# A change to a kernel

A Trainium2 kernel in Tile. Each change is traced through the code before it is run; then its result is given, and at the end why.

## The inputs

From the reference program:

~~~python
D_MODEL = 1024
BATCH = 1
SEQ = 256
DEPTH = 2
CHUNK = 64
N_MIXERS = 2
N_CONV_LAYERS = (DEPTH + 1) // 2
N_MLA_LAYERS = DEPTH // 2
D_FF = 2816
FFN_RES_WEIGHT = 0.5
CONV_WIDTH = 31
N_HEADS = 8
QK_NOPE = 128
QK_ROPE = 64
V_HEAD = 128
Q_LORA = 512
KV_LORA = 256
ROPE_THETA = 10000.0
Q_BLOCK = 128
RMS_EPS = 1e-6
POS_OFFSET_MAX = 65536
kernel_name = "hybrid_conformer_conv_mla_macaron"
_drawn_inputs = setup_inputs
def setup_inputs(seed: int = 0) -> dict:
    key = jax.random.key(seed)
    ks = jax.random.split(key, 24)
    f32 = jnp.float32
    def w(k, shape, fan_in):
        return jax.random.normal(k, shape, f32) * (fan_in ** -0.5)
    def gain(k, shape):
        return 1.0 + 0.02 * jax.random.normal(k, shape, f32)
    x = jax.random.normal(ks[0], (BATCH, SEQ, D_MODEL), f32)
    offset = jax.random.randint(ks[1], (BATCH, 1), 0, POS_OFFSET_MAX, dtype=jnp.int32)
    positions = offset + jnp.arange(SEQ, dtype=jnp.int32)[None, :]
    return {
        "x": x,
        "positions": positions,
        "ffn_norm1": gain(ks[2], (DEPTH, D_MODEL)),
        "ffn1_w1": w(ks[3], (DEPTH, D_MODEL, D_FF), D_MODEL),
        "ffn1_w3": w(ks[4], (DEPTH, D_MODEL, D_FF), D_MODEL),
        "ffn1_w2": w(ks[5], (DEPTH, D_FF, D_MODEL), D_FF),
        "mix_norm": gain(ks[6], (DEPTH, D_MODEL)),
        "ffn_norm2": gain(ks[7], (DEPTH, D_MODEL)),
        "ffn2_w1": w(ks[8], (DEPTH, D_MODEL, D_FF), D_MODEL),
        "ffn2_w3": w(ks[9], (DEPTH, D_MODEL, D_FF), D_MODEL),
        "ffn2_w2": w(ks[10], (DEPTH, D_FF, D_MODEL), D_FF),
        "conv_w_pw1": w(ks[11], (N_CONV_LAYERS, D_MODEL, 2 * D_MODEL), D_MODEL),
        "conv_w_dw": w(ks[12], (N_CONV_LAYERS, CONV_WIDTH, D_MODEL), CONV_WIDTH),
        "conv_norm": gain(ks[13], (N_CONV_LAYERS, D_MODEL)),
        "conv_w_pw2": w(ks[14], (N_CONV_LAYERS, D_MODEL, D_MODEL), D_MODEL),
        "mla_w_a": w(ks[15], (N_MLA_LAYERS, D_MODEL, Q_LORA + KV_LORA + QK_ROPE), D_MODEL),
        "mla_q_norm": gain(ks[16], (N_MLA_LAYERS, Q_LORA)),
        "mla_kv_norm": gain(ks[17], (N_MLA_LAYERS, KV_LORA)),
        "mla_w_uq": w(ks[18], (N_MLA_LAYERS, Q_LORA, N_HEADS, QK_NOPE + QK_ROPE), Q_LORA),
        "mla_w_ukv": w(ks[19], (N_MLA_LAYERS, KV_LORA, N_HEADS, QK_NOPE + V_HEAD), KV_LORA),
        "mla_w_o": w(ks[20], (N_MLA_LAYERS, N_HEADS * V_HEAD, D_MODEL), N_HEADS * V_HEAD),
        "final_norm": gain(ks[21], (D_MODEL,)),
    }
def setup_inputs(seed=0):
    import zlib
    import numpy as np
    out = dict(_drawn_inputs(seed))
    spreads = {}
    factors = {'ffn_norm1': 4.755,
     'mix_norm': 4.206,
     'ffn_norm2': 5.764,
     'conv_norm': 3.963,
     'mla_q_norm': 8.0,
     'mla_kv_norm': 8.0,
     'final_norm': 2.762}
    for name, (base, spread) in spreads.items():
        noise = np.random.default_rng([zlib.crc32(name.encode()), seed]).standard_normal(out[name].shape)
        drawn = base * np.exp(spread * noise) if base else spread * noise
        out[name] = __import__('jax').numpy.asarray(drawn.astype(out[name].dtype))
    for name, factor in factors.items():
        out[name] = (out[name] * factor).astype(out[name].dtype)
    return out
~~~

## The kernel

This version passes the check below. Parts that the changes do not touch are left out, as marked.

~~~python
import math
from contextlib import ExitStack
import numpy as np
import concourse.bass as bass
import concourse.tile as tile
from concourse import mybir
from concourse.masks import make_identity
from concourse._compat import with_exitstack
F32 = mybir.dt.float32
F32R = mybir.dt.float32r
BF16 = mybir.dt.bfloat16
I32 = mybir.dt.int32
AF = mybir.ActivationFunctionType
ALU = mybir.AluOpType
AX = mybir.AxisListType
P = 128
D = 1024
S = 256
NT = S // P
KT = D // P
DFF = 2816
NF = DFF // P
HB = 2048
CHUNK = 64
TAPS = 31
PAD = TAPS - 1
H = 8
NOPE = 128
ROPE = 64
VH = 128
QL = 512
KVL = 256
THETA = 10000.0
EPS = 1e-6
RAW_BUFS = 4
W_BUFS = 4
WARM = 23
PIECES = 2
BEHIND = 6
FAST = (0, 2, 4, 6, 8)
CONV_DVE = ((0, 0, 22, 0), (0, 0, 31, 1), (2, 0, 31, 2), (3, 22, 31, 2), (5, 0, 31, 2), (7, 0, 25, None))
CONV_POOL = ((0, 22, 31, 0), (1, 0, 31, 0), (1, 0, 31, 1), (3, 0, 22, 2), (6, 0, 25, None))
CONV_PE = ((6, 25, 31), (7, 25, 31))
CONV_FIRST = (0, 1)
CONV_LAST = (6, 7)
CONV_QUAD = 4
PH = 4
QO = 9
QT = S // PH
CONV_ORDER = (0, 2, 1, 3, 4, 5, 6, 7)
CONV_PLAIN = 4
SCALE = float((NOPE + ROPE) ** -0.5)
GCOL = {}
# ... lines 54 to 58 left out
NG = _n
def _parts(x, n, bits):
    out = []
    for _ in range(n):
        e = math.frexp(x)[1] - bits
        p = math.floor(x * 2.0 ** -e) * 2.0 ** e
        out.append(p)
        x -= p
    return out + [x]
@with_exitstack
def trunk(ctx: ExitStack, tc: tile.TileContext, x, xt, pos, invf, gains, gfin, wdw, wq,
          f1w13, f1w2, f2w13, f2w2, cw1, cw2, wa, wuq, wukv, wo, out):
    nc = tc.nc
    const = ctx.enter_context(tc.tile_pool(name="const", bufs=1))
    rawp = ctx.enter_context(tc.tile_pool(name="raw", bufs=RAW_BUFS))
    wp = ctx.enter_context(tc.tile_pool(name="w", bufs=W_BUFS))
    xp = ctx.enter_context(tc.tile_pool(name="x", bufs=1))
    tmp = ctx.enter_context(tc.tile_pool(name="tmp", bufs=2))
    small = ctx.enter_context(tc.tile_pool(name="small", bufs=4))
    dram = ctx.enter_context(tc.tile_pool(name="dram", bufs=1, space=bass.MemoryType.DRAM))
    ps = ctx.enter_context(tc.tile_pool(name="ps", bufs=1, space=bass.MemoryType.PSUM))
    n_uid = [0]
    def uid(s):
        n_uid[0] += 1
        return f"{s}_{n_uid[0]}"
    BANKS = {"A": 4, "B": 3, "C": 1}
    def bank(tag, name):
        return ps.tile([P, 512], F32, tag=tag, name=uid(name), bufs=BANKS[tag])
# ... lines 87 to 108 left out
    def order(ins, first):
        tc.add_manual_dep(ins.ins, first.name, mybir.DependencyInfo(
            mybir.DependencyClass.NoSync, mybir.DependencyReason.DATA), reason="order")
    def behind(ins):
        for first in ahead_of.get(ins.ins.engine, [])[-BEHIND:]:
            order(ins, first)
    def load(src, pieces=1):
        if isinstance(src, tuple) and src[0] == "fast":
            return load_fast(src[1])
        if isinstance(src, tuple):
            raw = rawp.tile([P, HB], F32, tag="raw", name=uid("raw"))
# ... lines 120 to 122 left out
        raw = rawp.tile([P, HB], F32, tag="raw", name=uid("raw"))
        hi = wp.tile([P, HB], F32R, tag="hi", name=uid("hi"))
        lo = wp.tile([P, HB], F32R, tag="lo", name=uid("lo"))
# ... lines 126 to 134 left out
    def load_fast(src):
        raw = rawp.tile([P, HB], F32, tag="raw", name=uid("raw"))
        sums = rawp.tile([P, HB], F32, tag="raw", name=uid("sums"))
# ... lines 138 to 144 left out
        for x, cols in ((raw, ((0, 512), (1024, 2048))), (sums, ((0, 1024), (1024, 2048)))):
            hi = wp.tile([P, HB], F32R, tag="hi", name=uid("hi"))
            lo = wp.tile([P, HB], F32R, tag="lo", name=uid("lo"))
# ... lines 148 to 152 left out
    def urgent(f):
        def g(*args, **kw):
            traced = nc.cur_bb.bb.instructions
            n = len(traced)
            with tc.high_priority():
                r = f(*args, **kw)
            last = {ins.engine: ins for ins in traced[n:]}
            for engine, ins in last.items():
                ahead_of.setdefault(engine, []).append(ins)
            return r
        return g
    def slots(b):
        return 2 if isinstance(blocks[b], tuple) and blocks[b][0] == "fast" else 1
    def load_ahead(ahead=W_BUFS - 2):
        b = n_used[0]
        while b < len(blocks) and slots(b) <= ahead:
            ahead -= slots(b)
            b += 1
        load_to(b)
    def load_to(last):
        while len(loaded) < last:
            loaded.append(load(blocks[len(loaded)], PIECES))
    def weights(n=1, more=True, ahead=W_BUFS - 2):
        out = []
        for _ in range(n):
            n_used[0] += 1
            if more:
                load_ahead(ahead)
            else:
                load_ahead(0)
            out.append(loaded[n_used[0] - 1])
        return out
    G = const.tile([P, NG], F32, name="G")
    h = [const.tile([P, D], F32, name=f"h{tb}") for tb in range(NT)]
    nc.scalar.dma_start(G, gains)
    xraw = rawp.tile([P, HB], F32, tag="raw", name="xraw")
    xk = xraw.rearrange("p (k t) -> p k t", t=S)
    nc.scalar.dma_start(xk[:, 1:2], xt[:, 1:2])
    first_raw = [rawp.tile([P, HB], F32, tag="raw", name=uid("raw")) for _ in range(2)]
    first_dma = []
    def fetch(to, src):
        dma = nc.sync.dma_start(to, src)
        if first_dma:
            order(dma, first_dma[-1].ins)
        first_dma.append(dma)
# ... lines 198 to 205 left out
    ident = const.tile([P, P], F32, name="ident")
    make_identity(nc, ident)
    neghalf = const.tile([P, 1], F32, name="neghalf")
    nc.gpsimd.memset(neghalf, -0.5)
    nc.scalar.activation(const.tile([P, 1], F32, name="silu"), neghalf, AF.Silu)
    still = const.tile([P, 256], BF16, name="still")
    nc.vector.memset(still, 0.0)
    def keep_warm(n, tag="C", after=None):
        b = bank(tag, "warm")
        for _ in range(n):
            mm = nc.tensor.matmul(b[:, :256], still[:, :P], still, start=True, stop=True)
            if after is not None:
                order(mm, after.ins)
    keep_warm(WARM)
    def mm3(o, ah, al, bh, bl, start, stop, after=()):
        mm = nc.tensor.matmul(o, ah, bl, start=start, stop=False)
        for a in after:
            order(mm, a.ins)
        nc.tensor.matmul(o, ah, bh, start=False, stop=False)
        return nc.tensor.matmul(o, al, bh, start=False, stop=stop)
    def some(o, kinds, ah, al, bh, bl, start, stop):
        for n, kind in enumerate(kinds):
            mm = nc.tensor.matmul(o, al if kind == "x" else ah, bl if kind == "l" else bh,
                                  start=start and n == 0, stop=stop and n == len(kinds) - 1)
        return mm
    def tbs(tb):
        return slice(tb * P, (tb + 1) * P)
    def rstd(src, n, name, scale_in=1.0):
        ss = small.tile([P, 2], F32, tag="ss", name=uid("ss"))
        for i in range(2):
            squares(ss, src, n, i, scale_in)
        return power(ss, n, name)
    def squares(ss, src, n, i, scale_in=1.0):
        nh = n // 2
        junk = tmp.tile([P, 512], F32, tag="s", name=uid("junk"))
        nc.scalar.activation(junk[:, :nh], src[:, i * nh:(i + 1) * nh], AF.Square, scale=scale_in,
                             accum_out=ss[:, i:i + 1])
    def power(ss, n, name):
        ms = small.tile([P, 2], F32, tag="ms", name=uid("ms"))
        nc.gpsimd.tensor_tensor(ms[:, 0:1], ss[:, 0:1], ss[:, 1:2], op=ALU.add)
        nc.gpsimd.tensor_scalar(ms[:, 1:2], ms[:, 0:1], 1.0 / n, EPS, op0=ALU.mult, op1=ALU.add)
        r = small.tile([P, 1], F32, tag="r", name=uid(name))
        nc.gpsimd.tensor_tensor(r, ms[:, 1:2], neghalf, op=ALU.pow)
        return r
    def transposed(src, q, n, after=(), turned=None):
        b = bank("B", "tp")
        for j in range(n):
            tp = nc.tensor.transpose(b[:, j * P:(j + 1) * P], src[:, (q + j) * P:(q + j + 1) * P], ident)
            if turned is not None:
                turned.append(tp)
            for a in after:
                order(tp, a.ins)
        return b
    @urgent
    def split_rows(src, q, n, gcol, dh, dl, tb, after=(), low_after=(), turned=None):
# ... lines 261 to 272 left out
    class Norm:
        def __init__(self, gname, half=False):
            self.col = GCOL[gname]
            self.half = half
            self.whole = False
            self.xh = xp.tile([P, KT, S], F32R, tag="Xh", name=uid("Xh"))
            self.xl = xp.tile([P, KT, S], F32R, tag="Xl", name=uid("Xl"))
            self.r = [None] * NT
            self.rh = [None] * NT
            self.turned = ()
            self.between = None
        def part(self, tb, q, after=(), low_after=()):
            split_rows(h[tb], 4 * q, 4, self.col, self.xh, self.xl, tb, after, low_after,
                       self.between if tb == 1 else None)
        @urgent
        def rms(self, tb):
            self.r[tb] = rstd(h[tb], D, "R")
            if self.half:
                r = small.tile([P, 1], F32, tag="rh", name=uid("rh"))
                nc.gpsimd.tensor_scalar(r, self.r[tb], 0.5, None, op0=ALU.mult)
                self.rh[tb] = r
        def early(self, i):
            if i == 1:
                self.part(0, 0)
            elif i == 2:
                self.part(0, 1)
                self.rms(0)
            elif i == 3:
                self.part(1, 0)
        def late(self):
            if not self.whole:
                self.part(1, 1)
                self.rms(1)
    @urgent
    def first_rows(X):
        act_last = dve_last = None
        for i in range(2):
            loaded.append((wp.tile([P, HB], F32R, tag="hi", name=uid("hi")),
                           wp.tile([P, HB], F32R, tag="lo", name=uid("lo"))))
# ... lines 312 to 331 left out
    class Plain:
        def __init__(self, gname, act):
            self.col = GCOL[gname]
            self.x = xp.tile([P, KT, S], F32, tag="Xh", name=uid("Xp"))
            self.ss = [small.tile([P, 2], F32, tag="ss", name=uid("ss")) for _ in range(NT)]
            self.turned = []
            self.dg = [xp.tile([P, P], F32, tag=f"dR{tb}", name=uid("dR")) for tb in range(NT)]
        @urgent
        def half(self, tb, i):
            squares(self.ss[tb], h[tb], D, i)
            if tb == 0 and i == 1:
                nc.scalar.activation(small.tile([P, 1], F32, tag="silu", name="sigm"), self.ss[0][:, 1:], AF.Sigmoid)
        @urgent
        def diagonal(self, tb):
            r = power(self.ss[tb], D, "R")
            nc.vector.tensor_scalar(self.dg[tb], ident, r, None, op0=ALU.mult)
        @urgent
        def turn(self, tb, q, after=()):
# ... lines 350 to 363 left out
        def early(self, i):
            self.half(i // 2, i % 2)
            if i % 2 == 1:
                self.diagonal(i // 2)
            if i == 2:
                for q in range(2):
                    self.turn(0, q)
        def late(self, after):
            for q in range(2):
                self.turn(1, q, after)
    class Final:
        def __init__(self, act):
            self.act = act
            self.gf = act.tile([P, D], F32, tag="gf", name="gf")
            nc.sync.dma_start(self.gf, gfin.partition_broadcast(P))
            self.e = [None] * NT
            self.n = [0] * NT
            self.y = {}
        def piece(self, tb, c):
            n = c.stop - c.start
            t = self.act.tile([P, 512], F32, tag="hg", name=uid("hg"), bufs=4)
            q = small.tile([P, 1], F32, tag="fq", name=uid("fq"))
            junk = tmp.tile([P, 512], F32, tag="s", name=uid("junk"))
# ... lines 387 to 390 left out
            if self.n[tb] < D:
                e = small.tile([P, 1], F32, tag="fe", name=uid("fe"))
# ... lines 393 to 395 left out
            r = small.tile([P, 1], F32, tag="r", name=uid("R"))
            m = small.tile([P, 1], F32, tag="ms", name=uid("ms"))
# ... lines 398 to 406 left out
    class Rows:
        def __init__(self, zh, zl, nk, last=False, sh=None, sl=None):
            self.zh, self.zl, self.nk, self.last = zh, zl, nk, last
            self.sh, self.sl = sh, sl
            self.o = {(tb, d): bank("A", "o") for tb in range(NT) for d in range(2)}
            self.begun = set()
            self.early = max(i for i in range(nk // 2 - 2) if sh is None or i not in FAST)
        def begin(self, key):
            first = key not in self.begun
            self.begun.add(key)
            return first
        def mm(self, part, i, tb, d, o, key, f1, o0=0, o1=512, after=()):
            hi, lo = part
            for j in range(2):
                f = 2 * i + j
                c = slice(j * D + d * 512 + o0, j * D + d * 512 + o1)
                mm3(o, self.zh[:, f, tbs(tb)], self.zl[:, f, tbs(tb)], hi[:, c], lo[:, c], self.begin(key),
                    f == f1 - 1, after)
        def block(self, i):
            part, = weights(1, True, W_BUFS - 1)
            for tb in range(NT):
                for d in range(2):
                    apart = self.last and (tb, d) == (1, 1)
                    self.mm(part, i, tb, d, self.o[tb, d], (tb, d), 2 * self.early + 2 if apart else self.nk)
# ... lines 431 to 447 left out
        def fold(self):
            p1, q6, p5, q7 = self.p
            left, right = slice(0, 512), slice(512, D)
            s1, w, z = (tmp.tile([P, 512], F32, tag="s", name=uid("fold")) for _ in range(3))
            v, y = (tmp.tile([P, 512], F32, tag="g", name=uid("fold")) for _ in range(2))
# ... lines 453 to 461 left out
        def finish(self, make_next, act):
            nb = self.nk // 2
            parts = weights(2)
            def add(tb, c, o):
                nc.vector.tensor_add(h[tb][:, c], o, h[tb][:, c])
            if self.last:
# ... lines 468 to 485 left out
    def ffn(X, make_next, beside=lambda: None):
        with tc.tile_pool(name=uid("ffn"), bufs=1) as act:
            return ffn_in(act, X, make_next, beside)
    def ffn_in(act, X, make_next, beside):
        Gh = act.tile([P, NF, S], F32R, tag="Gh", name=uid("Gh"))
        Gl = act.tile([P, NF, S], F32R, tag="Gl", name=uid("Gl"))
        Sh = act.tile([P, 3 * len(FAST), P], F32R, tag="Sh", name=uid("Sh"))
        Sl = act.tile([P, 3 * len(FAST), P], F32R, tag="Sl", name=uid("Sl"))
        first = {}
        def split(dh, dl, x):
            nc.scalar.copy(dh, x)
            nc.vector.tensor_sub(dl, x, dh.bitcast(F32))
        def combine(i, b0, b1):
            n = FAST.index(i)
            sx = act.tile([P, 4, P], F32, tag="sx", name=uid("sx"))
            v = sx.rearrange("p s (i q) -> p s i q", q=32)
            sub = lambda o, a, b: nc.gpsimd.tensor_tensor(o, a, b, op=ALU.subtract)
            sub(v[:, 3], b1[:, 0], b1[:, 1])
            sub(v[:, 0], b0[:, 0], v[:, 3])
            sub(v[:, 1], b1[:, 0], b0[:, 0])
            sub(v[:, 2], b0[:, 1], v[:, 0])
            split(Sh[:, 3 * n:3 * n + 3, :], Sl[:, 3 * n:3 * n + 3, :], sx[:, :3, :])
            split(Gh[:, 2 * i, tbs(1)], Gl[:, 2 * i, tbs(1)], sx[:, 3, :])
        def turn(c, tb, w, g):
            n = w // P
            t = act.tile([P, 512], F32, tag="gt", name=uid("gt"), bufs=2)
            nc.vector.transpose(t[:, :w], g[:, :w].rearrange("p (t j q) -> p j t q", t=n, q=32))
            d = dram.tile([P, w], F32, tag="gd", name=uid("gd"), bufs=4)
# ... lines 514 to 516 left out
            b = act.tile([P, 512], F32, tag="gb", name=uid("gb"), bufs=3)
# ... lines 518 to 528 left out
        for c in range(6):
# ... lines 530 to 567 left out
            for tb in range(NT):
                s = tmp.tile([P, 512], F32, tag="s", name=uid("s"))
                nc.scalar.activation(s[:, :w], u[0, tb][:, :w], AF.Silu, scale=X.r[tb])
                g = tmp.tile([P, 512], F32, tag="g", name=uid("g"))
                nc.vector.scalar_tensor_tensor(g[:, :w], u[0, tb][:, w:] if both else u[1, tb], X.rh[tb], s[:, :w],
                                               op0=ALU.mult, op1=ALU.mult)
                turn(c, tb, w, g)
        o = Rows(Gh, Gl, NF, make_next is Final, Sh, Sl)
        for i in range(NF // 2 - 2):
            (o.fast if i in FAST else o.block)(i)
            beside()
        return o.finish(make_next, act)
    def conv(X, make_next):
        with tc.tile_pool(name="conv", bufs=1) as act:
            return conv_in(act, X, make_next)
    def conv_in(act, X, make_next):
        ones = const.tile([P, P], F32, name="ones")
        nc.gpsimd.memset(ones, 1.0)
        V = act.tile([P, KT, PAD + S], F32, tag="V", name="V")
        nc.gpsimd.memset(V[:, :, :PAD], 0.0)
        Y = act.tile([P, KT, S], F32, tag="Y", name="Y")
        load_to(conv_block[3] + 1)
        WQ = act.tile([P, 4, QO, P], F32, tag="WQ", name="WQ")
        nc.sync.dma_start(WQ, wq)
        VQ = act.tile([P, 4, QO - 1 + QT], F32, tag="VQ", name="VQ")
        nc.gpsimd.memset(VQ[:, :, :QO - 1], 0.0)
        YQ = act.tile([P, PH, QT], F32, tag="YQ", name="YQ")
        acc = [bank(t, "acc") for t in "CB"]
        for a in acc:
            behind(nc.vector.memset(a, 0.0))
        def products(i, part, t, u, after=None):
            w = loaded[conv_block[i]]
            for k in range(KT):
                c = slice(k * 2 * P + part * P, k * 2 * P + (part + 1) * P)
                mm = nc.tensor.matmul(u[:, t], w[:, c], X.x[:, k, t], start=(k == 0), stop=(k == KT - 1))
                if after is not None:
                    order(mm, after.ins)
            return mm
        @urgent
        def glu(i, t, gate, u):
            n = t.stop - t.start
            sg = tmp.tile([P, 512], F32, tag="s", name=uid("sg"))
            nc.scalar.activation(sg[:, :n], gate[:, t], AF.Sigmoid)
            if i == CONV_QUAD:
                v = act.tile([P, PH, QT], F32, tag="vq", name="vq")
                by_phase = lambda a: a.rearrange("p (t f) -> p f t", f=PH)
                nc.vector.tensor_mul(v, by_phase(u[:, t]), by_phase(sg[:, :n]))
                d = dram.tile([P, S], F32, name="vqd")
                nc.sync.dma_start(d, v.rearrange("p f t -> p (f t)"))
                dv = d.rearrange("(g c) (f t) -> f c g t", c=32, t=QT)
                for f in range(PH):
                    nc.sync.dma_start(VQ[32 * f:32 * f + 32, :, QO - 1:], dv[f])
                return
            nc.vector.tensor_mul(V[:, i, PAD + t.start:PAD + t.stop], u[:, t], sg[:, :n])
        def quad(after):
            b = bank("A", "quad")
            for g in range(4):
                for o in range(QO):
                    mm = nc.tensor.matmul(b[:, g * QT:(g + 1) * QT], WQ[:, g, o, :],
                                          VQ[:, g, QO - 1 - o:QO - 1 - o + QT], start=(o == 0), stop=(o == QO - 1))
                    order(mm, after.ins)
            back(b)
            return mm
        @urgent
        def back(b):
            y = act.tile([P, S], F32, tag="vq", name="yq")
            nc.scalar.copy(y, b[:, :S])
            d = dram.tile([P, S], F32, name="yqd")
            nc.sync.dma_start(d, y)
            dv = d.rearrange("(f c) (g t) -> g c f t", c=32, t=QT)
            for g in range(4):
                nc.sync.dma_start(YQ[32 * g:32 * g + 32], dv[g])
        def made(k, t):
            if k != CONV_QUAD:
                return Y[:, k, t], lambda a: a
            return (YQ.rearrange("p f t -> p t f")[:, t.start // PH:t.stop // PH],
                    lambda a: a.rearrange("p (t f) -> p t f", f=PH))
        every = slice(0, S)
        steps = [(i, tbs(tb)) for tb in range(NT) for i in CONV_FIRST]
        steps += [(i, every) for i in range(KT) if i not in CONV_FIRST + CONV_LAST]
        steps += [(i, tbs(tb)) for tb in range(NT) for i in CONV_LAST]
        before = None
        for n, (i, t) in enumerate(steps):
            load_to(conv_block[min(i + 2, KT - 1)] + 1)
            gate, u = bank("A", "gate"), bank("A", "u")
            products(i, 1, t, gate, before)
            mm = products(i, 0, t, u)
            before = mm
            glu(i, t, gate, u)
            if n == 0:
                X.late((mm,))
            if i == CONV_LAST[0] - 1:
                before = quad(mm)
        last_product = before
        behind(nc.scalar.activation(small.tile([P, 1], F32, tag="silu", name="silu2"), neghalf, AF.Silu))
        load_to(conv_block[-4] + 1)
        n_used[0] = max(conv_block.values()) + 1
        part = {}
        odd = {}
        slot = [0]
        def taps_dve(k, j0, j1, t, after={}):
            slot[0] ^= 1
            c = slice(slot[0] * S, slot[0] * S + t.stop - t.start)
            out = Y[:, k, t]
            for j in range(j0, j1):
                v, w = V[:, k, j + t.start:j + t.stop], dw[:, k, j:j + 1]
                y = acc[(j - j0) % 2][:, c]
                if j - j0 < 2:
                    ins = nc.vector.tensor_scalar(y, v, w, None, op0=ALU.mult)
                else:
                    ins = nc.vector.scalar_tensor_tensor(out if j == j1 - 1 else y, v, w, y, op0=ALU.mult, op1=ALU.add)
                if j in after:
                    order(ins, after[j].ins)
                if j > j0:
                    order(ins, before.ins)
                before = ins
            nc.vector.tensor_add(out, acc[(j1 - j0) % 2][:, c], out)
        last_prod = [None]
        def taps_pool(k, j0, j1, t):
            if j1 - j0 < TAPS and k not in part:
                part[k] = act.tile([P, S], F32, name=uid("part"))
            if k not in odd:
                odd[k] = act.tile([P, S], F32, tag="odd", name=uid("odd"))
            y = [(part[k] if k in part else Y[:, k, :])[:, t], odd[k][:, t]]
            for j in range(j0, j1):
                v, w = V[:, k, j + t.start:j + t.stop], dw[:, k, j:j + 1]
                o = y[(j - j0) % 2]
                if j - j0 < 2:
                    nc.scalar.activation(o, v, AF.Copy, scale=w)
                else:
                    p = act.tile([P, S], F32, tag="prod", name=uid("prod"), bufs=6)
                    p = p[:, :t.stop - t.start]
                    last_prod[0] = nc.scalar.activation(p, v, AF.Copy, scale=w)
                    nc.gpsimd.tensor_tensor(o, o, p, op=ALU.add)
            nc.gpsimd.tensor_tensor(y[0], y[0], y[1], op=ALU.add)
        def taps_pe(t, done):
            b = bank("A", "y")
            y = {}
            for i, (k, j0, j1) in enumerate(CONV_PE):
                y[k] = b[:, i * P:(i + 1) * P]
                for j in range(j0, j1):
                    mm = nc.tensor.matmul(y[k], diag[k][:, j - j0, :], V[:, k, j + t.start:j + t.stop],
                                          start=(j == j0), stop=(j == j1 - 1))
                    done.append(mm)
            return y
        msb = {}
        sq = {}
        def square(k, t):
            if k not in sq:
                sq[k] = act.tile([P, S], F32, tag="sq", name=uid("sq"), bufs=4)
            y, view = made(k, t)
            return nc.scalar.activation(view(sq[k][:, t]), y, AF.Square)
        def total(k, tb):
            i = CONV_ORDER.index(k)
            if tb not in msb:
                msb[tb] = bank("B", "ms")
            return nc.tensor.matmul(msb[tb][:, :1], sq[k][:, tbs(tb)], ones[:, :1], start=(i == 0),
                                    stop=(i == KT - 1))
        Z = act.tile([P, KT, S], F32, tag="Z", name="Z")
        Zh = act.tile([P, KT - CONV_PLAIN, S], F32R, tag="Zh", name="Zh")
        Zl = act.tile([P, KT - CONV_PLAIN, S], F32R, tag="Zl", name="Zl")
# ... lines 729 to 732 left out
        def normed(tb, after=()):
            ms = small.tile([P, 1], F32, tag="msc", name=uid("msc"))
            on_dve = [nc.vector.tensor_scalar(ms, msb[tb][:, :1], 1.0 / D, EPS, op0=ALU.mult, op1=ALU.add)]
            rc = small.tile([P, 1], F32, tag="rc", name=uid("rc"))
            nc.gpsimd.tensor_tensor(rc, ms, neghalf, op=ALU.pow)
            dg = act.tile([P, P], F32, tag="dg", name=uid("dg"), bufs=2)
            nc.scalar.activation(dg, ident, AF.Copy, scale=rc)
            rb = bank("AC"[tb], "rb")
            brow[tb] = nc.tensor.matmul(rb[:, :P], ones, dg, start=True, stop=True)
            for a in after:
                order(brow[tb], a.ins)
            for k in rows_order:
                z = act.tile([P, P], F32, tag="z", name=uid("z"), bufs=6)
                y_, view = made(k, tbs(tb))
                zi = nc.vector.tensor_mul(view(z), y_, view(rb[:, :P]))
                g = G[:, g0 + k:g0 + k + 1]
                nc.scalar.activation(Z[:, k, tbs(tb)], z, AF.Silu, scale=g)
                if k < KT - CONV_PLAIN:
                    nc.scalar.activation(Zh[:, k, tbs(tb)], z, AF.Silu, scale=g)
                    nc.vector.tensor_sub(Zl[:, k, tbs(tb)], Z[:, k, tbs(tb)], Zh[:, k, tbs(tb)].bitcast(F32))
            return on_dve[0], zi
        halves = (tbs(0), tbs(1), every)
        for items, taps in ((CONV_DVE, taps_dve), (CONV_POOL, taps_pool)):
            for k, j0, j1, half in items:
                if half is not None:
                    taps(k, j0, j1, halves[half])
        for k, j0, j1, half in CONV_POOL:
            if half is not None and j1 - j0 < TAPS:
                t = halves[half]
                nc.vector.tensor_add(Y[:, k, t], Y[:, k, t], part[k][:, t])
        late = (CONV_QUAD, CONV_LAST[0] - 1)
        for k in CONV_ORDER:
            if k not in CONV_LAST + late:
                square(k, every)
        y, done = {}, {0: [], 1: []}
        sums = {}
        steps_of = {}
        def taps(tb):
            for items, f in ((CONV_DVE, taps_dve), (CONV_POOL, taps_pool)):
                for k, j0, j1, half in items:
                    if half is None:
                        f(k, j0, j1, tbs(tb), *([steps_of] if f is taps_dve else []))
        taps(0)
        for k in late:
            order(square(k, every), last_prod[0].ins)
        for k in CONV_ORDER:
            if k not in CONV_LAST:
                for i in range(NT):
                    order(total(k, i), last_product.ins)
        for tb in range(NT):
            y[tb] = taps_pe(tbs(tb), done[tb])
        def ends(tb, after, after_row):
            t = tbs(tb)
            @urgent
            def add():
                for k in CONV_LAST:
                    a = nc.vector.tensor_add(Y[:, k, t], y[tb][k], part[k][:, t] if k in part else Y[:, k, t])
                    square(k, t)
                for k in CONV_LAST:
                    sums[tb] = total(k, tb)
                    order(sums[tb], after.ins)
                return a
            a = add()
            ms, z = normed(tb, (after_row,))
            steps_of.update({0: a, 4: ms, 9: z})
        n = len(done[1])
        ends(0, done[1][n // 2 + 1], done[1][n * 3 // 4 + 1])
        taps(1)
        o = {}
        def mm(n, tb, d):
            f = rows_order[n]
            after = ()
            if (tb, d) == (0, 0):
                after = {4: [sums[1]], 6: [brow[1]]}[n] if n in (4, 6) else ()
            w = loaded[conv_block[-1 - f // 2]]
            c = slice(f % 2 * D + d * 512, f % 2 * D + d * 512 + 512)
            start, stop = n == 0, n == KT - 1
            if f >= KT - CONV_PLAIN:
                return nc.tensor.matmul(o[tb, d], Z[:, f, tbs(tb)], w[:, c], start=start, stop=stop)
            else:
                hi, lo = w
                return mm3(o[tb, d], Zh[:, f, tbs(tb)], Zl[:, f, tbs(tb)], hi[:, c], lo[:, c], start, stop, after)
        @urgent
        def add(tb, d):
            c = slice(d * 512, d * 512 + 512)
            nc.vector.tensor_add(h[tb][:, c], o[tb, d], h[tb][:, c])
        nxt = None
        for tb in range(NT):
# ... lines 821 to 840 left out
    def rope_tables():
        pi = const.tile([P, NT], I32, name="pi")
        fetch(pi, pos)
        fr = const.tile([P, 32], F32, name="fr")
        fetch(fr, invf)
        pf = const.tile([P, NT], F32, name="pf")
        nc.vector.tensor_copy(pf, pi)
        ang = const.tile([P, NT, 32], F32, name="ang")
        for tb in range(NT):
# ... lines 850 to 853 left out
        k = const.tile(shape, F32, name="turns")
        nc.vector.tensor_scalar(k, a, 1.0 / (2 * math.pi), magic, op0=ALU.mult, op1=ALU.add)
        nc.vector.tensor_scalar(k, k, -magic, None, op0=ALU.add)
        kh = const.tile(shape, F32, name="turns_h")
        nc.vector.tensor_scalar(kh, k, 1.0 / 2048, magic, op0=ALU.mult, op1=ALU.add)
        nc.vector.tensor_scalar(kh, kh, -magic, 2048.0, op0=ALU.add, op1=ALU.mult)
        kl = const.tile(shape, F32, name="turns_l")
        nc.vector.tensor_sub(kl, k, kh)
        r = const.tile(shape, F32, name="red")
# ... lines 863 to 868 left out
        ra = const.tile(shape, F32, name="red_abs")
# ... lines 870 to 872 left out
        cc = const.tile([P, NT, 2, 32], F32, name="cc")
        sn = const.tile([P, NT, 2, 32], F32, name="sn")
# ... lines 875 to 881 left out
    def rope(dst, src, n, cc, sn, tb):
        w = n * 64
        t1 = tmp.tile([P, 512], F32, tag="s", name=uid("rp1"))
        t2 = tmp.tile([P, 512], F32, tag="g", name=uid("rp2"))
        a = t1[:, :w].rearrange("p (n i f) -> p n i f", i=2, f=32)
        b = t2[:, :w].rearrange("p (n i f) -> p n i f", i=2, f=32)
        full = [P, n, 2, 32]
        nc.vector.tensor_tensor(a, src, cc[:, tb, :, :].unsqueeze(1).to_broadcast(full), op=ALU.mult)
        for i in range(2):
            nc.vector.tensor_tensor(b[:, :, i, :], src[:, :, 1 - i, :],
                                    sn[:, tb, i, :].unsqueeze(1).to_broadcast([P, n, 32]), op=ALU.mult)
        nc.vector.tensor_add(dst, t1[:, :w], t2[:, :w])
    def mla(X, make_next, cc, sn):
        with tc.tile_pool(name="mla", bufs=1) as act:
            return mla_in(act, X, make_next, cc, sn)
    def mla_in(act, X, make_next, cc, sn):
        R = X.r
        CQ = act.tile([P, H, S], F32R, tag="CQ", name="CQ")
        CQh, CQl = CQ[:, :4, :], CQ[:, 4:, :]
        CKh = act.tile([P, 2, S], F32R, tag="CKh", name="CKh")
        CKl = act.tile([P, 2, S], F32R, tag="CKl", name="CKl")
        KR = act.tile([P, 2, S], F32, tag="KR", name="KR")
        nc.gpsimd.memset(KR, 0.0)
        mq = const.tile([P, P], BF16, name="mq")
        nc.gpsimd.memset(mq, 0.0)
        nc.gpsimd.memset(mq[0:1, :CHUNK], 1.0)
        mk = const.tile([P, CHUNK], BF16, name="mk")
        nc.gpsimd.memset(mk, 0.0)
        nc.gpsimd.memset(mk[0:1, :], -1e30)
        def low(parts, w, tb):
            u = bank("A", "a")
            for a in range(2):
                hi, lo = parts[a]
                for j in range(4):
                    k = 4 * a + j
                    mm3(u[:, :w], X.xh[:, k, tbs(tb)], X.xl[:, k, tbs(tb)], hi[:, j * w:(j + 1) * w],
                        lo[:, j * w:(j + 1) * w], k == 0, k == KT - 1)
            return u
        @urgent
        def normed(u, n, tb):
            r2 = rstd(u[:, :n], n, "r2", scale_in=R[tb])
            rr = small.tile([P, 1], F32, tag="rr", name=uid("rr"))
            nc.gpsimd.tensor_tensor(rr, r2, R[tb], op=ALU.mult)
            cn = act.tile([P, n], F32, tag=f"cn{n}", name=uid("cn"), bufs=2)
            nc.vector.tensor_scalar(cn, u[:, :n], rr, None, op0=ALU.mult)
            return cn
        def key_rope(u, tb):
            kx = act.tile([P, 64], F32, tag="kx", name=uid("kx"), bufs=2)
            nc.vector.tensor_scalar(kx, u[:, KVL:KVL + ROPE], R[tb], None, op0=ALU.mult)
            kd = act.tile([P, 2, 64], F32, tag="kd", name=uid("kd"), bufs=2)
            for i in range(2):
                rope(kd[:, i, :], kx.rearrange("p (n i f) -> p n i f", n=1, i=2), 1, cc, sn, tb)
            return kd.rearrange("p i f -> p (i f)")
        parts = weights(2, False)
        cq, ck, kd = [], [], []
        for tb in range(NT):
# ... lines 938 to 943 left out
        for tb in range(NT):
# ... lines 945 to 948 left out
        QR = act.tile([P, 4, S], F32, tag="QR", name="QR")
        KN = xp.tile([P, H, S], F32, tag="Xh", name="KN")
        QN = xp.tile([P, H, S], F32, tag="Xl", name="QN")
        VV = act.tile([P, NT, H * VH], F32, tag="VV", name="VV")
        def nope(part, dst, nk, ch, cl, width, h0, heads):
            hi, lo = part
            for i in range(heads[0], heads[1], 2):
                b = bank("A", "nope")
                for e in range(2):
                    for k in range(nk):
                        c = slice(k * width + (i + e) * P, k * width + (i + e + 1) * P)
                        mm3(b[:, e * S:(e + 1) * S], hi[:, c], lo[:, c], ch[:, k, :], cl[:, k, :],
                            k == 0, k == nk - 1)
                nc.scalar.copy(dst[:, h0 + i:h0 + i + 2, :], b.rearrange("p (e t) -> p e t", t=S))
        (hi, lo), = weights()
        qr = []
        for tb in range(NT):
# ... lines 966 to 972 left out
            q = act.tile([P, 512], F32, tag="cn512", name=uid("qrope"), bufs=2)
            rope(q, u.rearrange("p (n i f) -> p n i f", i=2, f=32), H, cc, sn, tb)
            qr.append(q)
        part, = weights()
# ... lines 977 to 982 left out
        for tb in range(NT):
# ... lines 984 to 988 left out
        for tb in range(NT):
# ... lines 990 to 995 left out
        Oh = act.tile([P, H, S], F32R, tag="Oh", name="Oh")
        Ol = act.tile([P, H, S], F32R, tag="CQ", name="Ol")
        def scores(hd):
            b = bank("B", "sc")
            sc = {0: b[:, :P], 1: b[:, P:P + S]}
            for qb in range(NT):
                n = (qb + 1) * P
                nc.tensor.matmul(sc[qb], QN[:, hd, tbs(qb)], KN[:, hd, :n], start=True, stop=False)
                nc.tensor.matmul(sc[qb], QR[:, hd // 2, tbs(qb)], KR[:, hd % 2, :n], start=False, stop=False)
                nc.tensor.matmul(sc[qb][:, n - CHUNK:n], mq, mk, start=False, stop=True)
            return softmax(sc)
        @urgent
        def softmax(sc):
            nm = small.tile([P, NT], F32, tag="nm", name=uid("nm"))
            sm = small.tile([P, NT], F32, tag="sm", name=uid("sm"))
            pr = act.tile([P, 3 * P], F32, tag="pr", name=uid("pr"), bufs=3)
# ... lines 1012 to 1022 left out
        def probs(pr):
            b = transposed(pr, 0, 3)
            pt = act.tile([P, 3 * P], F32, tag="ptT", name=uid("ptT"), bufs=2)
            nc.scalar.copy(pt, b[:, :3 * P])
            return pt
        def values(hd, pt):
            b = bank("C", "pv")
            nc.tensor.matmul(b[:, :S], VV[:, 0, hd * VH:(hd + 1) * VH], pt[:, :S], start=True, stop=False)
            nc.tensor.matmul(b[:, P:S], VV[:, 1, hd * VH:(hd + 1) * VH], pt[:, S:], start=False, stop=True)
            nc.scalar.copy(Oh[:, hd, :], b[:, :S])
            nc.vector.tensor_sub(Ol[:, hd, :], b[:, :S], Oh[:, hd, :].bitcast(F32))
        pr, pt = {}, {}
        pr[0] = scores(0)
        part, = weights()
# ... lines 1037 to 1050 left out
    dw = const.tile([P, KT, TAPS], F32, name="dw")
    diag = {}
    apart = ExitStack()
    dpool = apart.enter_context(tc.tile_pool(name="diag", bufs=1))
    def diagonals():
        fetch(dw, wdw)
        for k, j0, j1 in CONV_PE:
            diag[k] = dpool.tile([P, j1 - j0, P], F32, name=f"diag{k}")
            for j in range(j0, j1):
                behind(nc.scalar.activation(diag[k][:, j - j0, :], ident, AF.Copy, scale=dw[:, k, j:j + 1]))
                yield
    todo = diagonals()
    def beside():
        for _ in range(4):
            next(todo, None)
    X = Norm("ffn1_0", half=True)
    first_rows(X)
    X.whole = True
    X = ffn(X, lambda act: Plain("mix_0", act), beside)
    for _ in todo:
        pass
    X = conv(X, lambda act: Norm("ffn2_0", half=True))
    apart.close()
    X = ffn(X, lambda act: Norm("ffn1_1", half=True))
    X = ffn(X, lambda act: Norm("mix_1"))
    cc, sn = rope_tables()
    X = mla(X, lambda act: Norm("ffn2_1", half=True), cc, sn)
# ... lines 1078 to 1082 left out
    def cols(w, width):
        k, n = w.shape
        return c(w.reshape(k // P, P, n // width, width).transpose(2, 1, 0, 3)).reshape(n // width, P, -1)
    def up(w1, w3):
        a = [cols(w[:, :2560], 512).reshape(5, P, 2, HB).transpose(0, 2, 1, 3).reshape(10, P, HB) for w in (w1, w3)]
        b = cols(np.concatenate([w1[:, 2560:], w3[:, 2560:]], axis=1), 512)
        b = b.reshape(1, P, 2, HB).transpose(2, 0, 1, 3)
        return np.stack([np.concatenate([a[i], b[i]]) for i in range(2)])
    def rows(w):
        k, n = w.shape
        return c(w.reshape(k // (2 * P), 2, P, n).transpose(0, 2, 1, 3)).reshape(k // (2 * P), P, 2 * n)
    def halves(w):
        k, n = w.shape
        return c(w.reshape(2, k // (2 * P), P, n).transpose(0, 2, 1, 3)).reshape(2, P, -1)
# ... lines 1097 to 1143 left out
def build(shapes):
    import concourse.bacc as _bacc
    nc = _bacc.Bacc("TRN2", target_bir_lowering=False, num_devices=1, dynamic_dma_scratch_size=1024)
    args = [nc.dram_tensor(f"in_{n}", s, mybir.dt.from_np(np.dtype(d)), kind="ExternalInput").ap()
            for n, s, d in shapes]
    out = nc.dram_tensor("out", (S, D), F32, kind="ExternalOutput").ap()
    with tile.TileContext(nc, schedule_with_timeline_sim=True) as tc:
        trunk(tc, *args, out)
    return nc
def kernel(**inputs):
    from concourse.bass_utils import run_bass_kernel_spmd as _run
    arrays = _layout(**{k: np.asarray(v) for k, v in inputs.items()})
    nc = build([(n, a.shape, a.dtype) for n, a in arrays.items()])
    r = _run(nc, [{f"in_{n}": a for n, a in arrays.items()}], core_ids=[0])
    return r.results[0]["out"].reshape(1, S, D)
~~~

## The check

Each version is built for the chip and then run in the instruction-level simulator with its race detector on. The run must end, and the outputs must be finite and agree with the reference within bounds. A version can fail by a data race, a semaphore race, a deadlock, NaN or inf, wrong values, a read of memory that it has not written, or a refusal by the build. The simulator fills memory that was never written with NaN and refuses most reads of bytes that still belong to an earlier tile. Tile gives a tile its slot at its first write; tiles of one tag take their slots in the order in which the code first writes them, while other ready work may be reordered; a deadlock over slots is found when the kernel is built.

## Change 1, to the kernel above

~~~diff
--- before.py
+++ after.py
@@ -38,9 +38,10 @@
 PIECES = 2
 BEHIND = 6
 FAST = (0, 2, 4, 6, 8)
-CONV_DVE = ((0, 0, 22, 0), (0, 0, 31, 1), (2, 0, 31, 2), (3, 22, 31, 2), (5, 0, 31, 2), (7, 0, 25, None))
-CONV_POOL = ((0, 22, 31, 0), (1, 0, 31, 0), (1, 0, 31, 1), (3, 0, 22, 2), (6, 0, 25, None))
-CONV_PE = ((6, 25, 31), (7, 25, 31))
+CONV_DVE = ((0, 0, 31, 0), (0, 0, 31, 1), (2, 0, 31, 2), (3, 22, 31, 2), (5, 0, 31, 2), (7, 0, 23, 0), (7, 0, 31, 1))
+CONV_POOL = ((1, 0, 31, 0), (1, 0, 31, 1), (3, 0, 22, 2), (6, 0, 25, 0), (7, 23, 31, 0), (6, 0, 25, 1))
+CONV_PE = ((6, 25, 31),)
+CONV_GATES = {2: {22: 4}, 5: {10: 6, 18: 7}}
 CONV_FIRST = (0, 1)
 CONV_LAST = (6, 7)
 CONV_QUAD = 4
@@ -592,9 +593,10 @@
         VQ = act.tile([P, 4, QO - 1 + QT], F32, tag="VQ", name="VQ")
         nc.gpsimd.memset(VQ[:, :, :QO - 1], 0.0)
         YQ = act.tile([P, PH, QT], F32, tag="YQ", name="YQ")
-        acc = [bank(t, "acc") for t in "CB"]
-        for a in acc:
-            behind(nc.vector.memset(a, 0.0))
+        both = bank("C", "acc")
+        behind(nc.vector.memset(both, 0.0))
+        acc = [both[:, :S], both[:, S:]]
+        ybank = bank("B", "y")
         def products(i, part, t, u, after=None):
             w = loaded[conv_block[i]]
             for k in range(KT):
@@ -603,6 +605,7 @@
                 if after is not None:
                     order(mm, after.ins)
             return mm
+        gated = {}
         @urgent
         def glu(i, t, gate, u):
             n = t.stop - t.start
@@ -611,14 +614,14 @@
             if i == CONV_QUAD:
                 v = act.tile([P, PH, QT], F32, tag="vq", name="vq")
                 by_phase = lambda a: a.rearrange("p (t f) -> p f t", f=PH)
-                nc.vector.tensor_mul(v, by_phase(u[:, t]), by_phase(sg[:, :n]))
+                gated[i, t.start] = nc.vector.tensor_mul(v, by_phase(u[:, t]), by_phase(sg[:, :n]))
                 d = dram.tile([P, S], F32, name="vqd")
                 nc.sync.dma_start(d, v.rearrange("p f t -> p (f t)"))
                 dv = d.rearrange("(g c) (f t) -> f c g t", c=32, t=QT)
                 for f in range(PH):
                     nc.sync.dma_start(VQ[32 * f:32 * f + 32, :, QO - 1:], dv[f])
                 return
-            nc.vector.tensor_mul(V[:, i, PAD + t.start:PAD + t.stop], u[:, t], sg[:, :n])
+            gated[i, t.start] = nc.vector.tensor_mul(V[:, i, PAD + t.start:PAD + t.stop], u[:, t], sg[:, :n])
         def quad(after):
             b = bank("A", "quad")
             for g in range(4):
@@ -637,6 +640,18 @@
             dv = d.rearrange("(f c) (g t) -> g c f t", c=32, t=QT)
             for g in range(4):
                 nc.sync.dma_start(YQ[32 * g:32 * g + 32], dv[g])
+        def taps_pe(t, done, after=None):
+            y = {}
+            for i, (k, j0, j1) in enumerate(CONV_PE):
+                y[k] = ybank[:, i * S + t.start:i * S + t.stop]
+                for j in range(j0, j1):
+                    mm = nc.tensor.matmul(y[k], diag[k][:, j - j0, :], V[:, k, j + t.start:j + t.stop],
+                                          start=(j == j0), stop=(j == j1 - 1))
+                    if after is not None:
+                        order(mm, after.ins)
+                    done.append(mm)
+            return y
+        y, done = {}, {0: [], 1: []}
         def made(k, t):
             if k != CONV_QUAD:
                 return Y[:, k, t], lambda a: a
@@ -656,18 +671,18 @@
             glu(i, t, gate, u)
             if n == 0:
                 X.late((mm,))
-            if i == CONV_LAST[0] - 1:
+            if (i, t.start) == (CONV_LAST[-1], 0):
                 before = quad(mm)
+                y[0] = taps_pe(tbs(0), done[0], before)
+                before = done[0][-1]
         last_product = before
         behind(nc.scalar.activation(small.tile([P, 1], F32, tag="silu", name="silu2"), neghalf, AF.Silu))
         load_to(conv_block[-4] + 1)
         n_used[0] = max(conv_block.values()) + 1
         part = {}
         odd = {}
-        slot = [0]
         def taps_dve(k, j0, j1, t, after={}):
-            slot[0] ^= 1
-            c = slice(slot[0] * S, slot[0] * S + t.stop - t.start)
+            c = slice(0, t.stop - t.start)
             out = Y[:, k, t]
             for j in range(j0, j1):
                 v, w = V[:, k, j + t.start:j + t.stop], dw[:, k, j:j + 1]
@@ -676,14 +691,16 @@
                     ins = nc.vector.tensor_scalar(y, v, w, None, op0=ALU.mult)
                 else:
                     ins = nc.vector.scalar_tensor_tensor(out if j == j1 - 1 else y, v, w, y, op0=ALU.mult, op1=ALU.add)
-                if j in after:
-                    order(ins, after[j].ins)
+                for a in [after[j]] if j in after else []:
+                    order(ins, a.ins)
+                if j in CONV_GATES.get(k, ()):
+                    order(ins, gated[CONV_GATES[k][j], 0].ins)
                 if j > j0:
                     order(ins, before.ins)
                 before = ins
             nc.vector.tensor_add(out, acc[(j1 - j0) % 2][:, c], out)
         last_prod = [None]
-        def taps_pool(k, j0, j1, t):
+        def taps_pool(k, j0, j1, t, after={}):
             if j1 - j0 < TAPS and k not in part:
                 part[k] = act.tile([P, S], F32, name=uid("part"))
             if k not in odd:
@@ -698,18 +715,11 @@
                     p = act.tile([P, S], F32, tag="prod", name=uid("prod"), bufs=6)
                     p = p[:, :t.stop - t.start]
                     last_prod[0] = nc.scalar.activation(p, v, AF.Copy, scale=w)
-                    nc.gpsimd.tensor_tensor(o, o, p, op=ALU.add)
+                    ins = nc.gpsimd.tensor_tensor(o, o, p, op=ALU.add)
+                    if "power" in after and j >= j0 + 6:
+                        order(last_prod[0], after["diagonal"].ins)
+                        order(ins, after["power"].ins)
             nc.gpsimd.tensor_tensor(y[0], y[0], y[1], op=ALU.add)
-        def taps_pe(t, done):
-            b = bank("A", "y")
-            y = {}
-            for i, (k, j0, j1) in enumerate(CONV_PE):
-                y[k] = b[:, i * P:(i + 1) * P]
-                for j in range(j0, j1):
-                    mm = nc.tensor.matmul(y[k], diag[k][:, j - j0, :], V[:, k, j + t.start:j + t.stop],
-                                          start=(j == j0), stop=(j == j1 - 1))
-                    done.append(mm)
-            return y
         msb = {}
         sq = {}
         def square(k, t):
@@ -734,9 +744,9 @@
             ms = small.tile([P, 1], F32, tag="msc", name=uid("msc"))
             on_dve = [nc.vector.tensor_scalar(ms, msb[tb][:, :1], 1.0 / D, EPS, op0=ALU.mult, op1=ALU.add)]
             rc = small.tile([P, 1], F32, tag="rc", name=uid("rc"))
-            nc.gpsimd.tensor_tensor(rc, ms, neghalf, op=ALU.pow)
+            power_ = nc.gpsimd.tensor_tensor(rc, ms, neghalf, op=ALU.pow)
             dg = act.tile([P, P], F32, tag="dg", name=uid("dg"), bufs=2)
-            nc.scalar.activation(dg, ident, AF.Copy, scale=rc)
+            diagonal = nc.scalar.activation(dg, ident, AF.Copy, scale=rc)
             rb = bank("AC"[tb], "rb")
             brow[tb] = nc.tensor.matmul(rb[:, :P], ones, dg, start=True, stop=True)
             for a in after:
@@ -750,28 +760,28 @@
                 if k < KT - CONV_PLAIN:
                     nc.scalar.activation(Zh[:, k, tbs(tb)], z, AF.Silu, scale=g)
                     nc.vector.tensor_sub(Zl[:, k, tbs(tb)], Z[:, k, tbs(tb)], Zh[:, k, tbs(tb)].bitcast(F32))
-            return on_dve[0], zi
+            return on_dve[0], power_, diagonal, zi
         halves = (tbs(0), tbs(1), every)
         for items, taps in ((CONV_DVE, taps_dve), (CONV_POOL, taps_pool)):
             for k, j0, j1, half in items:
-                if half is not None:
+                if k not in CONV_LAST:
                     taps(k, j0, j1, halves[half])
         for k, j0, j1, half in CONV_POOL:
-            if half is not None and j1 - j0 < TAPS:
+            if k not in CONV_LAST and j1 - j0 < TAPS:
                 t = halves[half]
                 nc.vector.tensor_add(Y[:, k, t], Y[:, k, t], part[k][:, t])
         late = (CONV_QUAD, CONV_LAST[0] - 1)
         for k in CONV_ORDER:
             if k not in CONV_LAST + late:
                 square(k, every)
-        y, done = {}, {0: [], 1: []}
         sums = {}
         steps_of = {}
+        shared = [(k, half) for k, j0, j1, half in CONV_POOL if j1 - j0 < TAPS]
         def taps(tb):
             for items, f in ((CONV_DVE, taps_dve), (CONV_POOL, taps_pool)):
                 for k, j0, j1, half in items:
-                    if half is None:
-                        f(k, j0, j1, tbs(tb), *([steps_of] if f is taps_dve else []))
+                    if k in CONV_LAST and half == tb:
+                        f(k, j0, j1, tbs(tb), steps_of)
         taps(0)
         for k in late:
             order(square(k, every), last_prod[0].ins)
@@ -779,24 +789,27 @@
             if k not in CONV_LAST:
                 for i in range(NT):
                     order(total(k, i), last_product.ins)
-        for tb in range(NT):
-            y[tb] = taps_pe(tbs(tb), done[tb])
+        y[1] = taps_pe(tbs(1), done[1], last_product)
         def ends(tb, after, after_row):
             t = tbs(tb)
             @urgent
             def add():
                 for k in CONV_LAST:
-                    a = nc.vector.tensor_add(Y[:, k, t], y[tb][k], part[k][:, t] if k in part else Y[:, k, t])
+                    x = [y[tb][k]] if k in y[tb] else []
+                    x += [part[k][:, t]] if (k, tb) in shared else []
+                    x += [Y[:, k, t]] if any(i[0] == k for i in CONV_DVE) else []
+                    if len(x) > 1:
+                        a = nc.vector.tensor_add(Y[:, k, t], *x)
                     square(k, t)
                 for k in CONV_LAST:
                     sums[tb] = total(k, tb)
                     order(sums[tb], after.ins)
                 return a
             a = add()
-            ms, z = normed(tb, (after_row,))
-            steps_of.update({0: a, 4: ms, 9: z})
+            ms, pw, dg, z = normed(tb, (after_row,))
+            steps_of.update({0: a, 4: ms, 9: z, "power": pw, "diagonal": dg})
         n = len(done[1])
-        ends(0, done[1][n // 2 + 1], done[1][n * 3 // 4 + 1])
+        ends(0, done[1][1], done[1][n - 1])
         taps(1)
         o = {}
         def mm(n, tb, d):
~~~

### Trace

1. The diff in its order.
   - Constants: `CONV_DVE`, `CONV_POOL`, `CONV_PE` redistribute the taps of channels 0 and 7 and write channel 6's Pool entry once per half. `CONV_GATES` is new.
   - `acc`: two [P,256] halves of one tag C bank instead of a C and a B bank. `ybank` is a tag B tile.
   - `glu`: records its DVE multiply in `gated`.
   - `taps_pe`: moves up, takes `after`, writes `ybank`. Its first call and `quad` go to step (7, 0).
   - `taps_dve`: drops `slot`, gains gate edges.
   - `taps_pool`: gains `after`, with edges to "power" and "diagonal". It uses tags "odd" and "prod" and the `part` tiles.
   - `normed` returns two more instructions. The loops select by `CONV_LAST`. `ends` picks its operands, and its indices into `done` change.

2. Is every tap of every channel produced?
   - Channel 0: DVE 0..30 on both halves. Channel 1: Pool on both. Channels 2 and 5: DVE. Channel 3: Pool 0..21 plus DVE 22..30. Channel 4: `quad`.
   - Channel 6: Pool 0..24 in both halves, PE 25..30.
   - Channel 7, half 0: DVE 0..22 plus Pool 23..30. Half 1: DVE 0..30.
   - In `ends`, k=6 gives `x = [y[tb][6], part[6]]`. k=7 with tb=0 gives `[part[7], Y]`; with tb=1 it gives `[Y]` alone and no add, while `a` is still bound by k=6.
   - No tap is missing or doubled. The add for k=6 has one PSUM input, which VectorE allows.

3. Do the two accumulators in one bank mix? For 23 taps, j=0 and 1 write halves 0 and 1. A middle trip, j=12, has parity 0. The last, j=22, reads parity 0 and writes `out`. The closing add reads `acc[23 % 2]`, half 1. For 31 taps the parity is the same; for 9 taps (22..30), j=30 has offset 8, parity 0, and the add reads half 1. DVE alone touches the bank, so no second engine collides there. The widest slice is 256 columns, the whole half. This closes.

4. Does the second PE group in `ybank` spoil the first? Half 0 writes columns 0..127 and half 1 columns 128..255. The Trainium skill's PSUM page says `first_mm` clears the bits of the bank but not its data. Half 0's six matmuls are complete before half 1 starts: `before = done[0][-1]` precedes the next products, and `y[1]` is ordered after `last_product`. Nothing adds to half 0 afterwards, so its sums stay. TensorE executes matmuls in program order.

5. Are the operands of the early `taps_pe` written? It runs after `glu(7, t0)`. It reads `V[:, 6, 25:153]` at the first tap and `V[:, 6, 30:158]` at the last. `glu(6, t0)` wrote columns 30..157 and the memset columns 0..29. `diag[6]` has six slices, all generated before `conv` by `beside()` in the first `ffn`, with `for _ in todo` to finish any left. Nothing asks for `diag[7]`, since `CONV_PE` holds only channel 6.

6. Do banks suffice? Tag B has three: `ybank`, `msb[0]`, `msb[1]`. This holds three live tiles, as `acc[1]` and the two `ms` tiles did. Turns from `X.late` are written earlier and are transient. Tag C serves `acc` until `taps(1)` ends, then `rb` of half 1, which is traced after it. Tag A loses the long-lived `y` tiles. No stall follows from this.

7. Can `CONV_GATES` name a missing key or form a loop? `gated[4, 0]`, `gated[6, 0]` and `gated[7, 0]` are all set in the step loop, since `every.start` is 0. Each edge runs from a multiply traced earlier to a tap traced later, both on DVE. The multiplies need PE products and a sigmoid, neither of which depends on these taps. No cycle here.

8. What slots does `odd` hold? The line is
   `odd[k] = act.tile([P, S], F32, tag="odd", name=uid("odd"))`
   with no `bufs`, inside `tc.tile_pool(name="conv", bufs=1)`. The tag has one slot. Tiles are kept in the dictionary by channel, so channel 6 asks once and reuses its tile in both halves.
   - Outside `CONV_LAST`: channel 1 for both halves consecutively, then channel 3. Each tile is finished before the next begins.
   - `taps(0)`: (6, 0, 25, 0) makes `odd[6]` and writes `odd[6][:, 0:128]` at j=1. Then (7, 23, 31, 0) makes `odd[7]`, first written at j=24.
   - `taps(1)`: (6, 0, 25, 1) finds 6 in `odd` and writes `odd[6][:, 128:256]`.

   The access order is therefore 6, 7, 6 through one slot. In the kernel before the change, the Pool entry of channel 6 was alone among the late items, so no other tile came between its halves.

9. Can `odd[7]` obtain the slot? Tile's release for `odd[6]` depends on all accessors of that tile, including those of `taps(1)`. So the first write of `odd[7]`, `nc.scalar.activation(o, v, AF.Copy, scale=w)` at j=24, waits for the closing `tensor_tensor(y[0], y[0], y[1])` of (6, half 1). Could the scheduler simply move all of (6, half 1) ahead of it? Its inputs `V[:, 6]` are available, so the slot order alone might permit that; the new edges have to be examined.

10. The edges on (6, half 1): in `taps(1)`, "power" is in `steps_of`, so from j=6 on `order(ins, after["power"].ins)` puts the Pool adds after the power of `normed(0)`, and the ACT products after its diagonal. At j=7 the add is into `odd[6]`.
    - The power reads `ms`, which reads `msb[0][:, :1]`.
    - That sum includes `total(7, 0)`, which reads `sq[7]` from `square(7, t)`.
    - The square reads `Y[:, 7, 0:128]` after `tensor_add(Y[:, 7, t], part[7], Y)`.
    - `part[7]` is complete only after the closing Pool add of (7, half 0), which reads `odd[7]`.
    - `odd[7]` needs the slot of `odd[6]`, whose last accessors follow the power.

    The chain closes on itself. Reordering cannot break it, because each link is a data dependency, a slot or an explicit edge.

11. Remaining places. "prod" has six buffers; j=2..5 of half 1 take four before the gated trips, and they drain into earlier adds. `part` still has three tiles (3, 6, 7 replacing 0, 3, 6), so its space is unchanged. `done[1]` has six entries, so indices 1 and 5 exist. The integer lookups in `taps_dve` ignore the string keys of `steps_of`.

12. Weighing: arithmetic, PSUM use and gate edges close. The single "odd" slot, used in the order 6, 7, 6, with the second use of 6 tied behind a result of 7, is a cycle on every schedule. No run can begin before it is met, since slots are settled during the build. The forecast is a deadlock found at the build.

Verdict before the run: it deadlocks (chance of passing: 4 in 100).

### Result

The version deadlocked.

~~~text
DeadlockException: Deadlock detected!
Tile odd_418_2486 (needed by I-2488, InstActivation from kernel.py::713) is waiting for a slot of tag 'odd' of pool 'conv' (bufs=1); all of that tag's slots are held by odd_393_2412.
Tile raw_513_2912 (needed by I-2915, InstDMACopy from kernel.py::130) is waiting for a slot of tag 'raw' of pool 'raw' (bufs=4); all of that tag's slots are held by raw_305_1987, raw_306_1989, raw_480_2737, raw_483_2745.
If the tiles on a line above must be live at the same time, raise bufs= for their tag or give some of them another tag.
  line 1169, in kernel: nc = build([(n, a.shape, a.dtype) for n, a in arrays.items()])
  line 1163, in build: with tile.TileContext(nc, schedule_with_timeline_sim=True) as tc:
~~~

## Trying a fix

Steps 8 to 10 found this fault. In the message, `odd_418_2486` is channel 7's tile and the holder `odd_393_2412` is channel 6's. Keying `odd` by half ends channel 6's first tile before `odd[7]` needs the slot, at no extra SBUF, unlike `bufs=2`.

~~~diff
--- before.py
+++ after.py
@@ -704,7 +704,7 @@
             if j1 - j0 < TAPS and k not in part:
                 part[k] = act.tile([P, S], F32, name=uid("part"))
-            if k not in odd:
-                odd[k] = act.tile([P, S], F32, tag="odd", name=uid("odd"))
-            y = [(part[k] if k in part else Y[:, k, :])[:, t], odd[k][:, t]]
+            if (k, t.start) not in odd:
+                odd[k, t.start] = act.tile([P, S], F32, tag="odd", name=uid("odd"))
+            y = [(part[k] if k in part else Y[:, k, :])[:, t], odd[k, t.start][:, t]]
             for j in range(j0, j1):
                 v, w = V[:, k, j + t.start:j + t.stop], dw[:, k, j:j + 1]
~~~

Each call of `taps_pool` now has its own tile, so the single slot passes through channel 6, channel 7 and channel 6 again, each released by its call's closing add. Neither channel 6's first tile nor channel 7's waits on the later power. SBUF stays the same. The `raw_513_2912` line is likely only work stalled behind the cycle. The remaining risk is a hidden wait in the left-out end of `conv_in`, or a bound exceeded; neither shows in the printed code. Chance of passing: 87 in 100.

The patched version passed the check.

The run confirms that keying `odd` by channel and half removes the cycle; it does not test the patch on a chip. The patch cures the fault for the check and keeps the new tap lists and edges. Channel 6's second half has its own tile, whose later adds still follow the power, but channel 7's first half no longer waits for those accesses to release the slot. The patch adds a wait: channel 1's second half, which had shared its first half's tile, now waits at its first write to `odd` for the first half's closing add. The printed code shows no second place to mend.

## Why change 1 failed

The deciding rule is that tiles of one tag share its `bufs` slots, and a slot passes on only when every traced access to its tile is done, including accesses in a later call. It comes from Tile's slot allocation, and the message's "(bufs=1)" confirms the count.

Before the change, channel 6 was the one late Pool item, so its tile could stay live across both halves while no other tile wanted the slot.

On a chip. The build stops while the instructions are being ordered, so no program exists and nothing reaches a chip.

The trace in hindsight. The forecast was right, and by the right cause: steps 8 to 10 hold and decide the case. Step 9 left open whether reordering might free the slot, and step 10 closed that question.

The result settles the doubt over whether the scheduler could slip past: it could not. The patched version keeps the lines of `acc`, `ybank`, the gates and the operands of `ends`, and its pass agrees with the trace's readings of them. Nothing in the finding rested on left-out lines.

To carry over. When tiles are cached by key under a tag with fewer slots than keys, list the uses in order. If a key returns after another key, check whether its later use waits on the other's result.
